# A change to a kernel

A Trainium2 kernel in raw Bass. Each change is traced through the code before it is run; then its result is given, and at the end why.

## The inputs

From the reference program:

~~~python
D_MODEL = 1024
BATCH = 1
SEQ = 256
DEPTH = 2
HEAD_DIM = 64
N_BRANCH = 4
ROPE_THETA = 500000.0
PARTIAL_ROT = HEAD_DIM // 4
Q_BLOCK = 128
NORM_EPS = 1e-6
DSA_HEADS = 4
IDX_HEADS = 8
IDX_DIM = 32
IDX_ROT = IDX_DIM // 4
DSA_TOPK_MAX = 256
SB_HEADS = 4
MOBA_HEADS = 4
MOBA_BLOCK = 256
MOBA_TOPK = 3
MOBA_Q_BLOCK = 64
MLA_HEADS = 4
MLA_Q_RANK = 256
MLA_KV_RANK = 128
MLA_NOPE = 64
MLA_ROPE = 32
MLA_V = 64
BRANCH_WIDTH = 4 * HEAD_DIM
D_FF = 4 * D_MODEL
IN_WIDTHS = (
    DSA_HEADS * HEAD_DIM, DSA_HEADS * HEAD_DIM, DSA_HEADS * HEAD_DIM,
    IDX_HEADS * IDX_DIM, IDX_DIM, IDX_HEADS,
    SB_HEADS * HEAD_DIM, SB_HEADS * HEAD_DIM, SB_HEADS * HEAD_DIM,
    MOBA_HEADS * HEAD_DIM, MOBA_HEADS * HEAD_DIM, MOBA_HEADS * HEAD_DIM,
    MLA_Q_RANK, MLA_KV_RANK, MLA_ROPE,
    N_BRANCH * D_MODEL,
)
N_IN = sum(IN_WIDTHS)
kernel_name = 'hybrid_gated_sparse_sb_moba_mla'
_drawn_inputs = setup_inputs
def setup_inputs(seed: int = 0) -> dict:
    key = jax.random.key(seed)
    ks = jax.random.split(key, 14)
    f32 = jnp.float32
    def nrm(k, shape, scale):
        return jax.random.normal(k, shape, f32) * scale
    return {
        'x': nrm(ks[0], (BATCH, SEQ, D_MODEL), 1.0),
        'norm_mix': 1.0 + nrm(ks[1], (DEPTH, D_MODEL), 0.05),
        'w_in': nrm(ks[2], (DEPTH, D_MODEL, N_IN), D_MODEL ** -0.5),
        'b_gate': nrm(ks[3], (DEPTH, N_BRANCH, D_MODEL), 0.1),
        'mla_q_norm': 1.0 + nrm(ks[4], (DEPTH, MLA_Q_RANK), 0.05),
        'mla_kv_norm': 1.0 + nrm(ks[5], (DEPTH, MLA_KV_RANK), 0.05),
        'w_uq': nrm(ks[6], (DEPTH, MLA_Q_RANK, MLA_HEADS * (MLA_NOPE + MLA_ROPE)), MLA_Q_RANK ** -0.5),
        'w_ukv': nrm(ks[7], (DEPTH, MLA_KV_RANK, MLA_HEADS * (MLA_NOPE + MLA_V)), MLA_KV_RANK ** -0.5),
        'w_branch': nrm(ks[8], (DEPTH, N_BRANCH, BRANCH_WIDTH, D_MODEL), BRANCH_WIDTH ** -0.5),
        'w_out': nrm(ks[9], (DEPTH, D_MODEL, D_MODEL), D_MODEL ** -0.5),
        'norm_mlp': 1.0 + nrm(ks[10], (DEPTH, D_MODEL), 0.05),
        'w_up': nrm(ks[11], (DEPTH, D_MODEL, D_FF), D_MODEL ** -0.5),
        'w_down': nrm(ks[12], (DEPTH, D_FF, D_MODEL), D_FF ** -0.5),
        'norm_final': 1.0 + nrm(ks[13], (D_MODEL,), 0.05),
    }
def setup_inputs(seed=0):
    import zlib
    import numpy as np
    out = dict(_drawn_inputs(seed))
    spreads = {}
    factors = {'mla_q_norm': 8.0, 'mla_kv_norm': 4.388}
    for name, (base, spread) in spreads.items():
        noise = np.random.default_rng([zlib.crc32(name.encode()), seed]).standard_normal(out[name].shape)
        drawn = base * np.exp(spread * noise) if base else spread * noise
        out[name] = jnp.asarray(drawn.astype(out[name].dtype))
    for name, factor in factors.items():
        out[name] = (out[name] * factor).astype(out[name].dtype)
    return out
~~~

## The kernel

This version passes the check below. Parts that the changes do not touch are left out, as marked.

~~~python
from contextlib import ExitStack
import concourse.bass as bass
from concourse import mybir
DEPTH, SEQ, D_MODEL, D_FF = 2, 256, 1024, 4096
P = 128
TT = SEQ // P
KT = D_MODEL // P
HEAD_DIM, N_BRANCH, HEADS = 64, 4, 4
IDX_HEADS, IDX_DIM, IDX_TOP = 8, 32, SEQ // 4
MLA_Q, MLA_KV, MLA_NOPE, MLA_ROPE = 256, 128, 64, 32
MLA_QK = MLA_NOPE + MLA_ROPE
# ... lines 12 to 21 stand in the diff
CHUNKS += [("out", half, kh) for half in range(2) for kh in range(2)]
CHUNKS += [("up", 0)] + [x for j in range(15) for x in (("up", j + 1), ("down", j))] + [("down", 15)]
NCH = len(CHUNKS)
CW = 2048
# ... lines 26 to 35 stand in the diff
    SMALL_AT.append(SMALL_AT[-1] + P * chunk_width(_c))
CONSTS = dict(ident=128, negsuf=128, negones=128, causal=128, past=128, rope=TT * 56, num=2)
CONST_AT, CONST_W = {}, 0
for _n, _w in CONSTS.items():
# ... lines 40 to 42 left out
GAIN_MIX, GAIN_MLP, GAIN_Q, GAIN_KV, GAIN_W = 0, 1024, 2048, 2304, 2432
def psum_plan():
    jobs, fills = {}, [0] * 8
    def add(job, bank):
# ... lines 47 to 55 stand in the diff
    stream += [("h2T", q) for q in range(4)]
# ... lines 57 to 63 stand in the diff
    for n, name in enumerate(["sq", "ik", "ckv", "sk", "cq", "iq", "mq", "mk", "mlaq0", "mlaq1", "mlak0", "mlak1"]):
        add(("T", name), 4 + n % 4)
    for qt in (1, 0):
        for r in range(4):
            add(("idx", qt, r), 4 + r)
    add(("T", "dq"), 6)
    add(("T", "dk"), 7)
    for s in range(16):
        add(("S", s), 4 + s % 2)
        if s >= 4:
            add(("PT", s), 6)
        if s % 2:
            add(("O", s // 2), 7)
    return jobs, fills
JOBS, FILLS = psum_plan()
def used_plan():
    plan, count = [], 0
# ... lines 81 to 87 stand in the diff
            b, turn = JOBS[fills]
            plan.append([b, turn + 1, FILLS[b]])
    return [(b, n, count if b is None else per) for b, n, per in plan], count
USED_BY, CHUNKS_USED = used_plan()
SQUARES, NORMED = 12, 12
NORMS, ROPES, POOL_LINKS, ACT_LINKS = 8, 6, 6 + 2 * 4 + 4, 8
def build(nc, x, w_small, w_big, gains, gate_bias, consts, out):
# ... lines 95 to 97 left out
    with ctx:
        def sb(name, shape, dt=F32, where=ctx):
            return where.enter_context(nc.sbuf_tensor(name, shape, dt))
        def sem(name):
            return ctx.enter_context(nc.semaphore(name))
        x_sb = sb("x_sb", [P, TT, D_MODEL])
# ... lines 104 to 112 left out
        aT_hi = sb("aT_hi", [P, KT, SEQ], F32R)
        aT_lo = sb("aT_lo", [P, KT, SEQ], F32R)
# ... lines 115 to 138 left out
        sqT, skT, mqT, mkT, dqT, dkT, iqT = (piece(n) for n in range(7))
        ikT = qk_region[:, 14 * 256:15 * 256]
# ... lines 141 to 144 left out
        with ExitStack() as first:
            zq = sb("zq", [P, TT, ZW], where=first)
# ... lines 147 to 149 left out
            ik_rep = sb("ik_rep", [P, TT, 4, IDX_DIM], where=first)
# ... lines 151 to 159 left out
        bank = [ctx.enter_context(nc.psum_tensor(f"bank{n}", [P, 512], F32)) for n in range(8)]
        def const(name, a=0, b=None):
            at = CONST_AT[name]
# ... lines 163 to 201 left out
        def wait_drained(e, l, job, more=0):
            b, turn = JOBS[job]
            e.wait_ge(drained[b], l * FILLS[b] + ONE + turn + 1 + more)
        def wait_empty(e, l, job, more=0):
            b, turn = JOBS[job]
            e.wait_ge(drained[b], l * FILLS[b] + ONE + turn + more)
        def wait_read(e, l, jobs, empty=None):
# ... lines 209 to 217 left out
        def wait_chunk_used(e, l, c, more=0):
            if CHUNKS[c][0] == "down" and CHUNKS[c][1] == FF_STEPS - 1:
                wait_filled(e, l, ("down", 1, 1))
                return
            signal, count, per_layer = USED_BY[c % NCH]
            e.wait_ge(chunk_used if signal is None else filled[signal],
# ... lines 224 to 229 left out
        def bank_of(job):
            return bank[JOBS[job][0]]
        def filled_of(job):
            return filled[JOBS[job][0]]
# ... lines 234 to 240 left out
            return ap.rearrange("p (a t) -> p a t", t=SEQ)
        SB_KIND, MOBA_KIND, MLA_KIND, DSA_KIND = range(4)
        def head_scale(s):
            return float(MLA_QK) ** -0.5 if s // 4 == MLA_KIND else 1.0
# ... lines 245 to 257 stand in the diff
            job = ("uq", tt)
            wait_filled(e, l, job)
            if tt == 0:
                e.activation(q_cat[:, tt, :], bank_of(job)[:, 0:384], ACT.Copy).then_inc(drained_of(job), 1)
            else:
                e.tensor_copy(q_cat[:, tt, :], bank_of(job)[:, 0:384]).then_inc(drained_of(job), 1)
        def evac_ukv(e, l, tt):
            job = ("ukv", tt)
            wait_filled(e, l, job)
            kv = bank_of(job)[:, :].rearrange("p (h d) -> p h d", h=HEADS)
# ... lines 268 to 277 left out
        def _(sp):
            def load(l, c):
# ... lines 280 to 284 left out
                else:
                    sp.dma_start(stage[:, c % RING, :], w_big[l, c - C_GATE, :, :]).then_inc(loaded[c % RING], 16)
            def load_mix_gain(l):
                sp.dma_start(gain[:, 0:GAIN_MLP], gains[l, 0:GAIN_MLP].partition_broadcast(P)).then_inc(mix_loaded, 16)
            def load_gains(l):
                sp.dma_start(gain[:, GAIN_MLP:], gains[l, GAIN_MLP:].partition_broadcast(P)).then_inc(gains_loaded, 16)
# ... lines 291 to 313 left out
        def _(pool):
# ... lines 315 to 332 left out
            def rope(l, name, src, heads, half, tab, dst=None, copies=1):
                x1, x2 = src[:, :, :, 0:half], src[:, :, :, half:2 * half]
                cos = rope_tab[:, :, tab:tab + half].unsqueeze(2).to_broadcast([P, TT, heads, half])
                sin = rope_tab[:, :, tab + half:tab + 2 * half].unsqueeze(2).to_broadcast([P, TT, heads, half])
                n = TT * heads * half
                tmp = [rope_tmp[:, k, 0:n].rearrange("p (t h d) -> p t h d", t=TT, h=heads) for k in range(4)]
                pool.wait_ge(roped, l * ROPES + ONE + list(ROPE_LINK).index(name))
                pool.tensor_tensor(tmp[0], x1, cos, ALU.mult)
                pool.tensor_tensor(tmp[1], x2, sin, ALU.mult)
                pool.tensor_tensor(tmp[2], x2, cos, ALU.mult)
                pool.tensor_tensor(tmp[3], x1, sin, ALU.mult).then_inc(pool_link, 1)
                pool.wait_ge(pool_link, l * POOL_LINKS + ROPE_LINK[name] + 1)
                if copies > 1:
                    tmp = [t.to_broadcast([P, TT, copies, half]) for t in tmp]
                d = src if dst is None else dst
                pool.tensor_tensor(d[:, :, :, 0:half], tmp[0], tmp[1], ALU.subtract)
                pool.tensor_tensor(d[:, :, :, half:2 * half], tmp[2], tmp[3], ALU.add).then_inc(roped, 1)
            def group_there(l, g):
                for tt in range(TT):
                    wait_drained(pool, l, (*g, tt))
            def heads_of(a, n, dim):
                return zq[:, :, a:a + n * dim].rearrange("p t (h d) -> p t h d", d=dim)
            with pool.Fori(0, DEPTH) as l:
                for tt in range(TT):
# ... lines 357 to 377 stand in the diff
                    if k >= 4:
                        pool.wait_ge(pool_sums, l * 8 + k - 3)
                    m = qk_region[:, 512 * (k % 4):512 * (k % 4) + 512]
                    pool.tensor_tensor(m, m, product[:, k % 3, :], ALU.add).then_inc(pool_sums, 1)
# ... lines 382 to 386 left out
        def _(act):
            def split_hi(l, c, i=None):
                n, more = (chunk_width(c), 0) if i is None else (CW, i * (1 if CHUNKS[c - RING][0] == "up" else 3))
                act.wait_ge(loaded[c % RING], (l * (NCH // RING) + c // RING + 1 + (0 if i is None else i * 2)) * 16)
                wait_chunk_used(act, l, c - RING, more)
                act.activation(w_hi[:, c % RING, 0:n], stage[:, c % RING, 0:n], ACT.Copy).then_inc(hi_ready, 1)
            def x_squares(l, n, after):
                for half in range(2):
                    wait_drained(act, l, after(n % 2, half))
                    cols = slice(512 * half, 512 * half + 512)
# ... lines 397 to 403 stand in the diff
                job = (name, q)
                wait_filled(act, l, job)
                act.activation(a_tiles(aT_hi, q), four(bank_of(job)), ACT.Copy).then_inc(a_hi_ready, 1)
            def evac_group(l, g):
                job = ("group", g, 0)
                wait_filled(act, l, job)
                b = bank_of(job)
                for k, (dst, src) in enumerate(group_pieces(g, 0, b)):
                    last = act.activation(dst, src, ACT.Copy)
                last.then_inc(drained_of(job), 1)
            def evac_t(l, name, dst, rows=P, scale=1.0):
                job = ("T", name)
                wait_filled(act, l, job)
                act.activation(dst, two(bank_of(job)[0:rows, :]), ACT.Copy, scale=scale).then_inc(drained_of(job), 1)
            def c_hi(l, name, a, n):
                job = ("T", name)
                wait_filled(act, l, job)
                act.activation(cT_hi[:, a:a + n, :], two(bank_of(job)[:, 0:256 * n]), ACT.Copy).then_inc(c_hi_ready, 1)
# ... lines 422 to 432 left out
            def head_start(l, s):
                S, pr = bank_of(("S", s)), probs[:, s % 2, :]
                if s // 4 == SB_KIND:
# ... lines 436 to 438 left out
                    act.activation(pr, pr, ACT.Exp, scale=-1.0).then_inc(act_link, 1)
                    act.wait_ge(act_link, l * ACT_LINKS + 2 * s + 2)
                    act.activation(pr, pr, ACT.Ln, bias=1.0).then_inc(ln_ready, 1)
                else:
                    act.wait_ge(negmax_ready, l * 12 + s - 3)
                    for qt, (a, b) in enumerate(((0, 128), (128, 384))):
                        last = act.activation(pr[:, a:b], S[:, a:b], ACT.Exp, bias=negmax[:, s % 2, qt:qt + 1],
                                              scale=head_scale(s), accum_out=rowsum[:, s % 2, qt:qt + 1])
                    last.then_inc(drained_of(("S", s)), 1)
            def gate_logits(l, j):
                job = ("gate", j)
                wait_filled(act, l, job)
                for f in range(2):
                    last = act.activation(gates[:, j, 256 * f:256 * f + 256], bank_of(job)[:, 256 * f:256 * f + 256],
# ... lines 453 to 459 left out
            def o_hi(l, p):
                wait_head_done(act, l, 2 * p + 1)
                act.activation(oT_hi[:, p, :], bank_of(("O", p))[:, 0:256], ACT.Copy).then_inc(o_hi_ready, 1)
            for tt in range(TT):
                act.dma_start(x_sb[:, tt, :], x[0, P * tt:P * tt + P, :]).then_inc(x_loaded, 16)
            act.dma_start(cst[:, :], consts).then_inc(consts_loaded, 16)
            act.dma_start(gain[:, 0:GAIN_MLP], gains[0, 0:GAIN_MLP].partition_broadcast(P)).then_inc(mix_loaded, 16)
            with act.Fori(0, DEPTH) as l:
                split_hi(l, 0)
                for tt in range(TT):
                    x_squares(l, tt, lambda tt, half: ("down", tt, half))
                    if tt == 0:
                        split_hi(l, 1)
# ... lines 473 to 500 stand in the diff
                    if c == 14:
                        evac_ukv(act, l, 0)
# ... lines 503 to 509 stand in the diff
                    for r in range(4):
                        job = ("idx", qt, r)
                        n = 4 * (1 - qt) + r
                        wait_filled(act, l, job)
# ... lines 514 to 516 left out
                        act.activation(rel[:, n % 2, 0:w], bank_of(job)[:, 0:w], ACT.Relu,
                                       scale=float(IDX_DIM) ** -0.5).then_inc(drained_of(job), 1)
                evac_t(l, "dq", dqT, scale=0.125)
# ... lines 520 to 553 left out
                def mlp(k, i=None):
# ... lines 555 to 557 left out
                    act.activation(act_sq[:, k % 3, :], bank_of(job)[:, :], ACT.Relu).then_inc(relu_ready, 1)
# ... lines 559 to 573 left out
        def _(dve):
# ... lines 575 to 589 left out
            def split_lo(l, c, i=None):
                n, more = (chunk_width(c), 0) if i is None else (CW, i * 6)
                dve.wait_ge(hi_ready, l * NCH + c + 1 + more)
                dve.tensor_tensor(w_lo[:, c % RING, 0:n], stage[:, c % RING, 0:n],
                                  w_hi[:, c % RING, 0:n].bitcast(F32), ALU.subtract).then_inc(lo_ready, 1)
            def residual(l, tt, half, job):
                wait_filled(dve, l, job)
                xs = x_sb[:, tt, 512 * half:512 * half + 512]
                dve.tensor_tensor(xs, bank_of(job)[:, :], xs, ALU.add).then_inc(drained_of(job), 1)
            def x_norm(l, n, gain_at):
                dve.wait_ge(rstd_ready, l * NORMS + n + 1)
                for half in range(2):
                    cols = slice(512 * half, 512 * half + 512)
                    dve.scalar_tensor_tensor(xn[:, n % 2, cols], x_sb[:, n % 2, cols], rstd[:, n:n + 1],
                                             gain[:, gain_at + 512 * half:gain_at + 512 * half + 512],
                                             ALU.mult, ALU.mult).then_inc(normed_ready, 1)
            def add_and_norm(l, name, jobs, first, gain_at, n, c=None):
                early = name == "h2T"
                for tt, half in ((0, 0), (1, 0), (0, 1)) if early else ((0, 0), (0, 1)):
                    residual(l, tt, half, jobs(tt, half))
                x_norm(l, first, gain_at)
                if not early:
                    residual(l, 1, 0, jobs(1, 0))
                if name is not None:
                    for q in range(2):
                        a_lo(l, name, q, n)
                residual(l, 1, 1, jobs(1, 1))
                if c is not None:
                    split_lo(l, c)
                x_norm(l, first + 1, gain_at)
                if name is not None:
                    for q in (2, 3):
                        a_lo(l, name, q, n)
            def c_norm_of(l, n, tt, at, to, width, gain_at):
                dve.wait_ge(rstd_ready, l * NORMS + n + 1)
                dve.scalar_tensor_tensor(c_norm[:, tt, to:to + width], zq[:, tt, at:at + width], rstd[:, n:n + 1],
                                         gain[:, gain_at:gain_at + width], ALU.mult, ALU.mult)\
                   .then_inc(normed_ready, 1)
            def a_lo(l, name, q, n):
                job = (name, q)
                dve.wait_ge(a_hi_ready, l * 12 + n + q + 1)
                dve.tensor_tensor(a_tiles(aT_lo, q), four(bank_of(job)), a_tiles(aT_hi, q).bitcast(F32),
                                  ALU.subtract).then_inc(drained_of(job), 1)
            def evac_group(l, g):
                job = ("group", g, 1)
                wait_filled(dve, l, job)
                for dst, src in group_pieces(g, 1, bank_of(job)):
                    last = dve.tensor_copy(dst, src)
                last.then_inc(drained_of(job), 1)
            def evac_t(l, name, dst, rows=P, w=512):
                job = ("T", name)
                wait_filled(dve, l, job)
                src = bank_of(job)[0:rows, 0:w]
                dve.tensor_copy(dst, two(src) if w == 512 else src).then_inc(drained_of(job), 1)
            def c_lo(l, name, a, n):
                job = ("T", name)
                dve.wait_ge(c_hi_ready, l * 2 + (1 if name == "ckv" else 2))
# ... lines 647 to 671 left out
            def index_mask():
# ... lines 673 to 675 left out
                dve.tensor_tensor(dsa_mask[:, 256:384], score[1][:, 256:384], causal, ALU.add).then_inc(mask_ready, 1)
# ... lines 677 to 691 left out
            def softplus(l, s):
                dve.wait_ge(ln_ready, l * 4 + s + 1)
                dve.scalar_tensor_tensor(probs[:, s % 2, :], bank_of(("S", s))[:, 0:384], 0.0, probs[:, s % 2, :],
                                         ALU.max, ALU.add).then_inc(probs_ready, 1)
# ... lines 696 to 699 left out
            def merge(l, n, q):
# ... lines 701 to 704 left out
                if n == 0:
                    dve.tensor_tensor(m, bank_of(job)[:, :], g, ALU.mult).then_inc(drained_of(job), 1)
# ... lines 707 to 710 left out
                dve.tensor_tensor(product[:, k % 3, :], bank_of(job)[:, :], g, ALU.mult).then_inc(drained_of(job), 1)
                if n == N_BRANCH - 1:
                    wait_drained(dve, l, job)
                    dve.wait_ge(pool_sums, l * 8 + 4 + q + 1)
                    dve.tensor_tensor(m, m, product[:, k % 3, :], ALU.add).then_inc(merged_ready, 1)
            def merged_lo(l, q):
                dve.wait_ge(a_hi_ready, l * 12 + 4 + q + 1)
                dve.tensor_tensor(aT_lo[:, 2 * q:2 * q + 2, :], merged[:, 2 * q:2 * q + 2, :],
                                  aT_hi[:, 2 * q:2 * q + 2, :].bitcast(F32), ALU.subtract)\
                   .then_inc(merged_lo_ready, 1)
            with dve.Fori(0, DEPTH) as l:
                dve.sem_clear(dve_link)
                split_lo(l, 0)
                dve.wait_ge(mix_loaded, l * 16 + 16)
# ... lines 725 to 757 stand in the diff
                        evac_ukv(dve, l, 1)
# ... lines 759 to 765 stand in the diff
                evac_t(l, "dk", dkT)
                for s in range(16):
                    if s >= 4:
                        head_max(l, s)
# ... lines 770 to 779 left out
                    split_lo(l, C_GATE + s + 2)
                for n in range(N_BRANCH):
# ... lines 782 to 785 left out
                    if n < N_BRANCH - 1:
                        split_lo(l, C_BRANCH + n + 2)
                    for q in range(1, 4):
                        merge(l, n, q)
                        if n == N_BRANCH - 1 and q >= 2:
                            merged_lo(l, q - 2)
                for q in (2, 3):
                    merged_lo(l, q)
                split_lo(l, C_BRANCH + 5)
                for k in range(3):
                    split_lo(l, C_OUT + k + 2)
                add_and_norm(l, "h2T", lambda tt, half: ("out", half, tt), 6, GAIN_MLP, 8, c=C_MLP + 1)
                split_lo(l, C_MLP + 2)
                def mlp(k, i=None):
                    more = 0 if i is None else i
                    job = ("up", k)
                    dve.wait_ge(relu_ready, l * FF_STEPS + k + 1 + 3 * more)
                    dve.scalar_tensor_tensor(act_sq[:, k % 3, :], bank_of(job)[:, :], 0.0, act_sq[:, k % 3, :],
                                             ALU.max, ALU.mult).then_inc(drained_of(job), 1)
                    if C_MLP + 3 + 2 * k < NCH:
                        split_lo(l, C_MLP + 3 + 2 * k, i)
# ... lines 807 to 809 left out
                    if C_MLP + 4 + 2 * k < NCH:
                        split_lo(l, C_MLP + 4 + 2 * k, i)
# ... lines 812 to 820 left out
        def _(pe):
# ... lines 822 to 826 left out
            def wait_chunk(l, c, i=None):
                pe.wait_ge(lo_ready, l * NCH + RING + c + 1 + (0 if i is None else i * 6))
            def weights(c, width):
                n = chunk_width(c)
                return [w[:, c % RING, 0:n].rearrange("p (k f) -> p k f", f=width) for w in (w_hi, w_lo)]
            def x_transposes(l, name, n, tt, later=0):
                for q in (2 * tt, 2 * tt + 1):
                    job = (name, q)
                    pe.wait_ge(normed_ready, l * NORMED + NORMED * later + n + q + 1)
                    wait_empty(pe, l, job, FILLS[JOBS[job][0]] * later)
                    for k in range(4):
                        at = P * (4 * (q % 2) + k)
# ... lines 839 to 859 stand in the diff
            def latent(l, c, name, width, first, n):
                hi, lo = weights(c, width)
                wait_chunk(l, c)
                for tt in range(TT):
                    job = (name, tt)
                    wait_read(pe, l, [("T", "cq" if name == "uq" else "ckv")], empty=job)
                    t = slice(P * tt, P * tt + P)
                    for k in range(n):
                        last = products(bank_of(job)[:, 0:width], cT_hi[:, first + k, t], cT_lo[:, first + k, t],
                                        hi[:, k, :], lo[:, k, :], k == 0, k == n - 1)
                    last.then_inc(filled_of(job), 1)
            def transposes(l, name, blocks):
                job = ("T", name)
                wait_empty(pe, l, job)
                for n, block_of in enumerate(blocks):
                    for tt in range(TT):
                        src = block_of(tt)
                        last = pe.transpose(bank_of(job)[0:src.shape[1], 256 * n + P * tt:256 * n + P * tt + P], src, ident)
                last.then_inc(filled_of(job), 1)
            def z_blocks(at, n=2):
                return [lambda tt, a=at + P * k: zq[:, tt, a:a + P] for k in range(n)]
            def wait_group(l, g):
                for tt in range(TT):
                    wait_drained(pe, l, ("group", g, tt))
            def index_products(l):
                pe.wait_ge(roped, l * ROPES + ONE + 3)
                for qt in (1, 0):
                    w = P * (qt + 1)
                    for r in range(4):
                        job = ("idx", qt, r)
                        wait_read(pe, l, [("T", "iq"), ("T", "ik")] if (qt, r) == (1, 0) else [], empty=job)
                        rows = slice(32 * r, 32 * r + 32)
# ... lines 892 to 894 left out
                        last.then_inc(filled_of(job), 1)
            def head_operands(s):
                kind, h = s // 4, s % 4
# ... lines 898 to 900 left out
                rows = slice(64 * (h % 2), 64 * (h % 2) + 64)
                return q[rows, h // 2, :], k[rows, h // 2, :]
            def head_logits(l, s):
                job = ("S", s)
                S, (q, k) = bank_of(job), head_operands(s)
                kind = s // 4
# ... lines 907 to 928 left out
                last.then_inc(filled_of(job), 1)
            def head_turn(l, s):
# ... lines 931 to 943 left out
                last.then_inc(filled_of(job), 1)
            def head_values(l, s):
                kind, h = s // 4, s % 4
                job = ("O", s // 2)
                wait_read(pe, l, [("S", s) if kind == SB_KIND else ("PT", s)], empty=job if s % 2 == 0 else None)
                v = v_mla if kind == MLA_KIND else values[:, :, {SB_KIND: 0, MOBA_KIND: 1, DSA_KIND: 2}[kind], :]
                cols = slice(64 * h, 64 * h + 64)
                o = bank_of(job)[64 * (s % 2):64 * (s % 2) + 64, :]
                pT = probsT[:, s % 2, :]
                pe.matmul(o[:, 0:256], v[:, 0, cols], pT[:, 0:256], start=True, stop=False)
                pe.matmul(o[:, 128:256], v[:, 1, cols], pT[:, 256:384], start=False, stop=True)\
                  .then_inc(filled_of(job) if s % 2 else first_of_pair, 1)
            def one_tile(c, dst, a_hi, a_lo, k_tiles, tile):
                cols = slice(P * tile, P * tile + P)
                hi, lo = weights(c, chunk_width(c) // k_tiles)
                for k in range(k_tiles):
                    pe.matmul(dst, hi[:, k, cols], a_lo[:, k, :], start=k == 0, stop=False)
                    pe.matmul(dst, hi[:, k, cols], a_hi[:, k, :], start=False, stop=False)
                    last = pe.matmul(dst, lo[:, k, cols], a_hi[:, k, :], start=False, stop=k == k_tiles - 1)
                return last
            def two_tiles(c, job, a_hi, a_lo, k_tiles, first):
                for f in range(2):
                    last = one_tile(c, bank_of(job)[:, 256 * f:256 * f + 256], a_hi, a_lo, k_tiles, first + f)
                last.then_inc(filled_of(job), 1)
            x_transposes(0, "hT", 0, 0)
            with pe.Fori(0, DEPTH) as l:
# ... lines 970 to 978 stand in the diff
                    elif CHUNKS[c][0] == "uq":
# ... lines 980 to 995 stand in the diff
                    if c == 12:
                        pe.wait_ge(roped, l * ROPES + ONE + 3)
                        transposes(l, "iq", z_blocks(IQ))
                    if c == 14:
                        pe.wait_ge(roped, l * ROPES + ONE + 4)
                        transposes(l, "mq", z_blocks(MQ))
                        transposes(l, "mk", z_blocks(MK))
                pe.wait_ge(roped, l * ROPES + ONE + 5)
                for tt in range(TT):
                    wait_drained(pe, l, ("ukv", tt))
# ... lines 1006 to 1011 left out
                transposes(l, "dq", z_blocks(DQ))
                transposes(l, "dk", z_blocks(DK))
                for s in range(16):
                    head_logits(l, s)
                    wait_chunk(l, C_GATE + s)
# ... lines 1017 to 1030 left out
                def out_product(c, tt, kk):
                    _, half, kh = CHUNKS[c]
# ... lines 1033 to 1036 left out
                    if k == KT - 1:
                        last.then_inc(filled_of(job), 1)
# ... lines 1039 to 1041 left out
                for c in (C_OUT, C_OUT + 1):
                    wait_chunk(l, c)
                    for kk in range(4):
                        if kk % 2 == 0:
                            pe.wait_ge(merged_lo_ready, l * 4 + 2 * (c - C_OUT) + kk // 2 + 1)
                        for tt in range(TT):
                            last = out_product(c, tt, kk)
                    if c == C_OUT:
                        last.then_inc(chunk_used, 1)
                for tt in range(TT):
                    wait_empty(pe, l, ("out", 1, tt))
                    for c in (C_OUT + 2, C_OUT + 3):
                        if tt == 0:
                            wait_chunk(l, c)
                        for kk in range(4):
                            if (tt, c, kk) == (1, C_OUT + 3, 2):
                                x_transposes(l, "h2T", 8, 0)
                            last = out_product(c, tt, kk)
                        if tt == 1 and c == C_OUT + 2:
# ... lines 1061 to 1067 stand in the diff
                def down_part(j, tt, half):
                    c = C_MLP + 2 + 2 * j if j < FF_STEPS - 1 else NCH - 1
                    hi, lo = weights(c, D_MODEL)
                    job = ("down", tt, half)
                    for k in range(2):
                        t = slice(256 * k + P * tt, 256 * k + P * tt + P)
                        cols = slice(512 * half, 512 * half + 512)
                        last = products(bank_of(job)[:, :], uT_hi[:, j % 3, t], uT_lo[:, j % 3, t],
                                        hi[:, k, cols], lo[:, k, cols], j == 0 and k == 0, j == FF_STEPS - 1 and k == 1)
                    if j == FF_STEPS - 1:
                        last.then_inc(filled_of(job), 1)
                    elif (tt, half) == (1, 1):
                        last.then_inc(chunk_used, 1)
                def wait_down(j, i=None):
                    wait_chunk(l, C_MLP + 2 + 2 * j if j < FF_STEPS - 1 else NCH - 1, i)
                    pe.wait_ge(u_lo_ready, l * FF_STEPS + j + 1 + (0 if i is None else 3 * i))
                def down(j, i=None):
                    wait_down(j, i)
# ... lines 1086 to 1106 stand in the diff
                        up(j + 1, i)
                        down(j, i)
                up(14)
                down(13)
                up(15)
                for tt in range(TT):
                    for j in (14, 15):
                        if tt == 0:
                            wait_down(j)
                        for half in range(2):
                            if (tt, j, half) == (1, 15, 1):
                                x_transposes(l, "hT", 0, 0, later=1)
                            down_part(j, tt, half)
_SHAPES = ["x", "w_small", "w_big", "gains", "gate_bias", "consts"]
def kernel(**inputs):
    import numpy as np
    import concourse.bacc as bacc
    from concourse.bass_utils import run_bass_kernel_spmd
    w = {k: np.asarray(v) for k, v in inputs.items()}
    f32 = np.float32
    def tiles(a):
        return a.reshape(-1, P, a.shape[1]).transpose(1, 0, 2).reshape(P, -1)
    w_small = np.empty((DEPTH, SMALL_AT[-1]), f32)
    w_big = np.empty((DEPTH, NCH - C_GATE, P, CW), f32)
# ... lines 1131 to 1138 stand in the diff
                a = w["w_ukv"][l]
            elif kind == "gate":
                a = w["w_in"][l, :, GATE0 + 256 * n[0]:GATE0 + 256 * n[0] + 256]
            elif kind == "branch":
                a = w["w_branch"][l, PROJ_ORDER[n[0]]]
            elif kind == "out":
                a = w["w_out"][l, 512 * n[1]:512 * n[1] + 512, 512 * n[0]:512 * n[0] + 512]
            elif kind == "up":
# ... lines 1147 to 1149 left out
            if c < C_GATE:
                w_small[l, SMALL_AT[c]:SMALL_AT[c + 1]] = tiles(a).ravel()
            else:
                w_big[l, c - C_GATE] = tiles(a)
    gains = np.empty((DEPTH + 1, GAIN_W), f32)
    bias = np.empty((DEPTH + 1, P, 32), f32)
# ... lines 1156 to 1183 left out
        args.append(nc.dram_tensor(name, a.shape, mybir.dt.from_np(a.dtype), kind="ExternalInput").ap())
# ... lines 1185 to 1188 left out
~~~

## The check

Each version is built for the chip and then run in the instruction-level simulator with its race detector on. The run must end, and the outputs must be finite and agree with the reference within bounds. A version can fail by a data race, a semaphore race, a deadlock, NaN or inf, wrong values, a read of memory that it has not written, or a refusal by the build. The simulator fills memory that was never written with NaN and refuses most reads of bytes that still belong to an earlier tile.

## Change 1, to the kernel above

~~~diff
--- before.py
+++ after.py
@@ -12,10 +12,13 @@
 NORM_EPS, ROPE_THETA = 1e-6, 500000.0
 BW = HEADS * HEAD_DIM
 GATE0 = 3016
-GROUPS = [(1024, 296), (2856, 160), (2344, 512), (1320, 512), (512, 512), (1832, 512), (0, 512)]
+GROUPS = [((1024, 296), (2856, 160)), ((2344, 512),), ((1320, 512),), ((512, 512),), ((1832, 512),), ((0, 512),)]
+GROUP_W = [sum(w for _, w in parts) for parts in GROUPS]
 IK, IW, SQ, CKV, KR, CQ, SK, IQ, MQ, MK, DQ, DK, ZW = 0, 32, 40, 296, 424, 456, 712, 968, 1224, 1480, 1736, 1992, 2248
-CHUNKS = [("group", g, half) for g in range(6) for half in range(2)] + [("uq",), ("ukv",)]
-CHUNKS += [("group", 6, 0), ("group", 6, 1)]
+QUARTERS = 4
+CHUNKS = [("group", 0, quarter) for quarter in range(QUARTERS)]
+CHUNKS += [("group", g, half) for g in range(1, 5) for half in range(2)] + [("uq",), ("ukv",)]
+CHUNKS += [("group", 5, 0), ("group", 5, 1)]
 CHUNKS += [("gate", j) for j in range(16)]
 PROJ_ORDER = [1, 2, 3, 0]
 CHUNKS += [("branch", n) for n in range(N_BRANCH)]
@@ -26,10 +29,12 @@
 C_GATE, C_BRANCH, C_OUT, C_MLP = 16, 32, 36, 40
 RING = 3
 FF_STEPS = D_FF // 256
+def parts_of(g):
+    return QUARTERS if g == 0 else 2
 def chunk_width(c):
     kind = CHUNKS[c]
     if kind[0] == "group":
-        return 4 * GROUPS[kind[1]][1]
+        return GROUP_W[kind[1]] * KT // parts_of(kind[1])
     return {"uq": 2 * HEADS * MLA_QK, "ukv": HEADS * 2 * MLA_NOPE}.get(kind[0], CW)
 SMALL_AT = [0]
 for _c in range(C_GATE):
@@ -47,9 +52,9 @@
         jobs[job] = (bank, fills[bank])
         fills[bank] += 1
     stream = [("hT", q) for q in range(4)]
-    for g in range(6):
+    for g in range(5):
         stream += [("group", g, 0), ("group", g, 1)]
-    stream += [("uq", 0), ("uq", 1), ("ukv", 0), ("ukv", 1), ("group", 6, 0), ("group", 6, 1)]
+    stream += [("uq", 0), ("uq", 1), ("ukv", 0), ("ukv", 1), ("group", 5, 0), ("group", 5, 1)]
     stream += [("gate", j) for j in range(16)]
     stream += [("proj", n, q) for n in range(N_BRANCH) for q in range(4)]
     stream += [("out", half, tt) for half in range(2) for tt in range(TT)]
@@ -57,7 +62,7 @@
     for n, job in enumerate(stream):
         add(job, n % 4)
     for j in range(FF_STEPS):
-        add(("up", j), (2, 3, 0)[j % 3])
+        add(("up", j), j % 3)
     for tt in range(TT):
         for half in range(2):
             add(("down", tt, half), 4 + 2 * tt + half)
@@ -81,7 +86,7 @@
     for kind in CHUNKS:
         fills = {"group": ("group", *kind[1:2], 1), "uq": ("uq", 1), "ukv": ("ukv", 1), "gate": kind,
                  "branch": ("proj", kind[-1], 3), "out": ("out", *kind[1:2], 1), "up": kind}.get(kind[0])
-        if fills is None or (kind[0] in ("group", "out") and kind[2] == 0):
+        if fills is None or (kind[0] in ("group", "out") and kind[2] < (parts_of(kind[1]) if kind[0] == "group" else 2) - 1):
             count += kind != ("down", FF_STEPS - 1)
             plan.append([None, count, None])
         else:
@@ -245,13 +250,11 @@
         def group_pieces(g, tt, b):
             if g == 0:
                 rep = b[:, 8:IDX_DIM].unsqueeze(1).to_broadcast([P, 4, IDX_DIM - 8])
-                return [(ik_rep[:, tt, :, 8:IDX_DIM], rep), (zq[:, tt, IK:IK + 296], b[:, 0:296])]
-            if g == 1:
-                return [(zq[:, tt, CKV:CKV + 160], b[:, 0:160])]
-            if g in (5, 6):
-                at = MQ if g == 5 else DQ
+                return [(ik_rep[:, tt, :, 8:IDX_DIM], rep), (zq[:, tt, IK:IK + GROUP_W[0]], b[:, 0:GROUP_W[0]])]
+            if g in (4, 5):
+                at = MQ if g == 4 else DQ
                 return [(zq[:, tt, at:at + 512], b[:, :])]
-            v, at, first = {2: (1, CQ, True), 3: (0, SK, False), 4: (2, IQ, True)}[g]
+            v, at, first = {1: (1, CQ, True), 2: (0, SK, False), 3: (2, IQ, True)}[g]
             a, c = (0, 256) if first else (256, 0)
             return [(values[:, tt, v, :], b[:, a:a + 256]), (zq[:, tt, at:at + 256], b[:, c:c + 256])]
         def evac_uq(e, l, tt):
@@ -357,21 +360,20 @@
                     norm_factor(l, tt)
                 group_there(l, ("group", 0))
                 rope(l, "ik", heads_of(IK, 1, IDX_DIM), 1, 4, 16, dst=ik_rep, copies=4)
-                group_there(l, ("group", 1))
                 rope(l, "kr", heads_of(KR, 1, MLA_ROPE), 1, 16, 24,
                      dst=k_cat[:, :, :].rearrange("p t (h d) -> p t h d", h=HEADS)[:, :, :, MLA_NOPE:MLA_QK], copies=4)
                 for n in (2, 3):
                     norm_factor(l, n)
                 for n in (4, 5):
                     norm_factor(l, n)
+                group_there(l, ("group", 3))
+                rope(l, "iq", heads_of(IQ, IDX_HEADS, IDX_DIM), IDX_HEADS, 4, 16)
                 group_there(l, ("group", 4))
-                rope(l, "iq", heads_of(IQ, IDX_HEADS, IDX_DIM), IDX_HEADS, 4, 16)
-                group_there(l, ("group", 5))
                 rope(l, "m", heads_of(MQ, 8, HEAD_DIM), 8, 8, 0)
                 group_there(l, ("uq",))
                 rope(l, "mlaq", q_cat[:, :, :].rearrange("p t (h d) -> p t h d", h=HEADS)[:, :, :, MLA_NOPE:MLA_QK],
                      HEADS, 16, 24)
-                group_there(l, ("group", 6))
+                group_there(l, ("group", 5))
                 rope(l, "d", heads_of(DQ, 8, HEAD_DIM), 8, 8, 0)
                 for k in range(8):
                     wait_drained(pool, l, ("proj", 1 + k // 4, k % 4))
@@ -397,7 +399,7 @@
                     act.activation(junk[n % 2][:, cols], x_sb[:, n % 2, cols], ACT.Square, scale=D_MODEL ** -0.5,
                                    accum_out=sumsq[:, n, half:half + 1]).then_inc(squares_ready, 1)
             def c_squares(l, n, tt, at, width):
-                wait_drained(act, l, ("group", 1 if at == CKV else 2, tt))
+                wait_drained(act, l, ("group", 0 if at == CKV else 1, tt))
                 act.activation(small_junk[n - 2][:, 0:width], zq[:, tt, at:at + width], ACT.Square,
                                scale=float(width) ** -0.5, accum_out=sumsq[:, n, 0:1]).then_inc(squares_ready, 1)
             def a_hi(l, name, q):
@@ -473,28 +475,24 @@
                     for q in (2 * tt, 2 * tt + 1):
                         a_hi(l, "hT", q)
                 for c in range(C_GATE):
-                    if c == 2:
+                    if c == 4:
                         evac_group(l, 0)
-                    if c == 4:
+                        for tt in range(TT):
+                            c_squares(l, 2 + tt, tt, CKV, MLA_KV)
+                    if c == 6:
+                        evac_t(l, "sq", sqT, scale=0.125)
                         evac_group(l, 1)
                         for tt in range(TT):
-                            c_squares(l, 2 + tt, tt, CKV, MLA_KV)
-                    if c == 5:
-                        evac_t(l, "sq", sqT, scale=0.125)
-                    if c == 6:
+                            c_squares(l, 4 + tt, tt, CQ, MLA_Q)
+                    if c == 8:
+                        c_hi(l, "ckv", 2, 1)
                         evac_group(l, 2)
-                        for tt in range(TT):
-                            c_squares(l, 4 + tt, tt, CQ, MLA_Q)
-                    if c == 7:
-                        c_hi(l, "ckv", 2, 1)
-                    if c == 8:
-                        evac_group(l, 3)
                     if c == 9:
                         c_hi(l, "cq", 0, 2)
                     if c == 10:
+                        evac_group(l, 3)
+                    if c == 12:
                         evac_group(l, 4)
-                    if c == 12:
-                        evac_group(l, 5)
                     if c == 13:
                         evac_uq(act, l, 0)
                         evac_t(l, "iq", iqT)
@@ -503,7 +501,7 @@
                     if c == 15:
                         evac_t(l, "mq", mqT, scale=0.125)
                     split_hi(l, c + 2)
-                evac_group(l, 6)
+                evac_group(l, 5)
                 for h in range(2):
                     evac_t(l, f"mlaq{h}", mla_qT[0:MLA_QK, 2 * h:2 * h + 2, :], rows=MLA_QK)
                 for qt in (1, 0):
@@ -725,33 +723,29 @@
                 add_and_norm(l, "hT", lambda tt, half: ("down", tt, half), 0, GAIN_MIX, 0, c=1)
                 dve.wait_ge(gains_loaded, l * 32 + 32)
                 for c in range(C_GATE):
-                    if c == 2:
+                    if c == 4:
                         evac_group(l, 0)
-                    if c == 3:
                         for tt in range(TT):
                             wait_drained(dve, l, ("group", 0, tt))
                         dve.tensor_scalar(idx_w[:, :, :], zq[:, :, IW:IW + 8], float(IDX_HEADS) ** -0.5, None, ALU.mult)
-                    if c == 4:
-                        evac_group(l, 1)
-                    if c == 5:
-                        evac_t(l, "ik", ikT, w=256)
+                    if c == 6:
                         for tt in range(TT):
                             c_norm_of(l, 2 + tt, tt, CKV, MLA_Q, MLA_KV, GAIN_KV)
-                    if c == 6:
-                        evac_group(l, 2)
+                        evac_group(l, 1)
+                        evac_t(l, "ik", ikT, w=256)
                     if c == 7:
                         for tt in range(TT):
                             c_norm_of(l, 4 + tt, tt, CQ, 0, MLA_Q, GAIN_Q)
+                    if c == 8:
+                        evac_group(l, 2)
                         c_lo(l, "ckv", 2, 1)
-                    if c == 8:
-                        evac_group(l, 3)
                     if c == 9:
                         evac_t(l, "sk", skT)
                         c_lo(l, "cq", 0, 2)
                     if c == 10:
+                        evac_group(l, 3)
+                    if c == 12:
                         evac_group(l, 4)
-                    if c == 12:
-                        evac_group(l, 5)
                     if c == 13:
                         evac_uq(dve, l, 1)
                     if c == 14:
@@ -759,7 +753,7 @@
                     if c == 15:
                         evac_t(l, "mk", mkT)
                     split_lo(l, c + 2)
-                evac_group(l, 6)
+                evac_group(l, 5)
                 for h in range(2):
                     evac_t(l, f"mlak{h}", mla_kT[0:MLA_QK, 2 * h:2 * h + 2, :], rows=MLA_QK)
                 index_scores(l)
@@ -839,21 +833,21 @@
                         last = pe.transpose(bank_of(job)[:, P * k:P * k + P], xn[:, tt, at:at + P], ident)
                     last.then_inc(filled_of(job), 1)
             def group_part(l, c, tt):
-                _, g, half = CHUNKS[c]
-                width = GROUPS[g][1]
+                _, g, part = CHUNKS[c]
+                width, per_part = GROUP_W[g], KT // parts_of(g)
                 hi, lo = weights(c, width)
                 if tt == 0:
                     wait_chunk(l, c)
                 job = ("group", g, tt)
-                if half == 0:
+                if part == 0:
                     wait_empty(pe, l, job)
                 if g == 0:
-                    wait_drained(pe, l, ("hT", 2 * tt + half))
-                for kk in range(4):
-                    k, t = 4 * half + kk, slice(P * tt, P * tt + P)
+                    wait_drained(pe, l, ("hT", 2 * tt + part // 2))
+                for kk in range(per_part):
+                    k, t = per_part * part + kk, slice(P * tt, P * tt + P)
                     last = products(bank_of(job)[:, 0:width], aT_hi[:, k, t], aT_lo[:, k, t],
                                     hi[:, kk, :], lo[:, kk, :], k == 0, k == KT - 1)
-                if half == 1:
+                if part == parts_of(g) - 1:
                     last.then_inc(filled_of(job), 1)
                 elif tt == 1:
                     last.then_inc(chunk_used, 1)
@@ -970,9 +964,9 @@
                 for tt in range(TT):
                     if tt == 1:
                         x_transposes(l, "hT", 0, 1)
-                    for c in range(2):
+                    for c in range(QUARTERS - 1):
                         group_part(l, c, tt)
-                for c in range(2, C_GATE):
+                for c in range(QUARTERS - 1, C_GATE):
                     if CHUNKS[c][0] == "group":
                         for tt in range(TT):
                             group_part(l, c, tt)
@@ -980,16 +974,16 @@
                         latent(l, c, "uq", HEADS * MLA_QK, 0, 2)
                     else:
                         latent(l, c, "ukv", HEADS * 2 * MLA_NOPE, 2, 1)
-                    if c == 4:
+                    if c == 5:
                         wait_group(l, 0)
                         transposes(l, "sq", z_blocks(SQ))
                         pe.wait_ge(roped, l * ROPES + ONE + 1)
                         transposes(l, "ik", [lambda tt: ik_rep[:, tt, :, :].rearrange("p r d -> p (r d)")])
-                    if c == 6:
+                    if c == 7:
                         pe.wait_ge(normed_ready, l * NORMED + 6)
                         transposes(l, "ckv", [lambda tt: c_norm[:, tt, MLA_Q:MLA_Q + MLA_KV]])
                     if c == 8:
-                        wait_group(l, 3)
+                        wait_group(l, 2)
                         transposes(l, "sk", z_blocks(SK))
                         pe.wait_ge(normed_ready, l * NORMED + 8)
                         transposes(l, "cq", [lambda tt, a=P * k: c_norm[:, tt, a:a + P] for k in range(2)])
@@ -1061,7 +1055,7 @@
                             last.then_inc(chunk_used, 1)
                 def up(j, i=None):
                     more = 0 if i is None else i
-                    c = C_MLP - 1 + 2 * j
+                    c = C_MLP if j == 0 else C_MLP - 1 + 2 * j
                     wait_chunk(l, c, i)
                     wait_empty(pe, l, ("up", j), more)
                     two_tiles(c, ("up", j), aT_hi, aT_lo, KT, 0)
@@ -1086,21 +1080,11 @@
                     for tt in range(TT):
                         for half in range(2):
                             down_part(j, tt, half)
-                for tt in range(TT):
-                    if tt == 1:
-                        x_transposes(l, "h2T", 8, 1)
-                    for j in range(2):
-                        if tt == 0:
-                            wait_chunk(l, C_MLP + j)
-                            wait_empty(pe, l, ("up", j))
-                        for q in (2 * tt, 2 * tt + 1):
-                            wait_drained(pe, l, ("h2T", q))
-                        t = slice(P * tt, P * tt + P)
-                        for f in range(2):
-                            last = one_tile(C_MLP + j, bank_of(("up", j))[:, 256 * f + P * tt:256 * f + P * tt + P],
-                                            aT_hi[:, :, t], aT_lo[:, :, t], KT, f)
-                        if tt == 1:
-                            last.then_inc(filled_of(("up", j)), 1)
+                x_transposes(l, "h2T", 8, 1)
+                for q in range(4):
+                    wait_drained(pe, l, ("h2T", q))
+                up(0)
+                up(1)
                 down(0)
                 with pe.Fori(0, 4) as i:
                     for j in (1, 2, 3):
@@ -1131,8 +1115,9 @@
     for l in range(DEPTH):
         for c, (kind, *n) in enumerate(CHUNKS):
             if kind == "group":
-                first, width = GROUPS[n[0]]
-                a = w["w_in"][l, 512 * n[1]:512 * n[1] + 512, first:first + width]
+                rows = D_MODEL // parts_of(n[0])
+                a = np.concatenate([w["w_in"][l, rows * n[1]:rows * n[1] + rows, first:first + width]
+                                    for first, width in GROUPS[n[0]]], axis=1)
             elif kind == "uq":
                 a = w["w_uq"][l]
             elif kind == "ukv":
~~~

### Trace

1. The hunks in order.
 - `GROUPS`/`GROUP_W`/`CHUNKS`: groups 0 and 1 merge into one of width 456, cut into four quarters. The other groups renumber to 1..5.
 - `parts_of`, `chunk_width`: widths of the `stage`, `w_hi` and `w_lo` slots.
 - `psum_plan`: the stream loses two fills, and `up` moves to banks `j % 3`.
 - `used_plan`: which signal frees a ring slot.
 - `group_pieces`, pool `group_there` and `c_squares`: renumbered.
 - ACT and DVE loops over `c`: evacuations and the CKV norms move to other trips.
 - PE `group_part`: part instead of half, with `chunk_used` increments.
 - PE start: three chunks under the `tt` loop instead of two, and transposes at shifted trips.
 - PE `up` and the MLP start: the split pass becomes `up(0)`, `up(1)`.
 - Host packing: rows per part and a concatenation.

2. Chunk list. Quarters take c = 0..3, groups 1..4 take c = 4..11, uq is 12, ukv is 13, and group 5 takes 14 and 15. The total is 16, so `C_GATE = 16` still holds. Quarter width is 456 * 8 / 4 = 912, within CW = 2048. The host packs `rows = 1024 / 4 = 256`, which is 2 k-tiles of 456 columns, also 912. `per_part = 2` gives k = 0..7 over the parts. Widths agree.

3. Merged columns. Part (1024, 296) gives 0..295 and (2856, 160) gives 296..455, matching IK = 0 and CKV = 296 with KR = 424. One copy of 456 lands in `zq` at 0..455. A 456-column fp32 output is 1824 bytes, inside a 2 KiB bank. The Trainium skill limits one matmul's output to one bank, and this keeps to it.

4. Banks. The stream is now 4 + 10 + 4 + 2 + 16 + 16 + 4 + 4 = 60, so the h2T fills at 56..59 take banks 0..3. `up(0)` on bank 0 follows h2T 0 there, and `up(1)` on bank 1 follows h2T 1. Bank 2 has h2T 2 and then `up(2)`. The order in the plan matches the order of the fills: h2T first, then ups. `wait_empty` in `up` covers reuse. Inside `Fori(0, 4)`, one trip runs three ups, one per bank, so `more = i` adds one per bank. This holds.

5. `used_plan`. For group 0, `kind[2] < 3` sends quarters 0..2 to `chunk_used` with counts 1, 2, 3, and quarter 3 to the bank of `("group", 0, 1)`. On PE, `elif tt == 1: last.then_inc(chunk_used, 1)` fires for c = 0, 1, 2 in that order during the second pass. Counts and order agree.

6. PE start, layer 0. Before the loop: `x_transposes(0, "hT", 0, 0)`, filling hT 0 and 1. Inside: `for tt in range(TT): if tt == 1: x_transposes(l, "hT", 0, 1)`, then `for c in range(QUARTERS - 1): group_part(l, c, tt)`. For tt = 0 this runs c = 0, 1, 2, and each executes `wait_chunk(l, c)` because `if tt == 0`. Only after c = 2 at tt = 0 does PE reach the transposes that fill hT 2 and 3. Question: can chunk 2 be split before those transposes exist?

7. ACT side. The order is `split_hi(l, 0)`; tt = 0: `x_squares`, `split_hi(l, 1)`, `a_hi` for q = 0, 1; tt = 1: `x_squares`, `a_hi` for q = 2, 3. Only then comes the loop `for c in range(C_GATE)`, whose first trip ends in `split_hi(l, c + 2)`, which is `split_hi(l, 2)`. `a_hi` for q = 2 begins with `wait_filled(act, l, job)` for `("hT", 2)`. That fill comes from PE's `x_transposes(l, "hT", 0, 1)`. So ACT cannot split chunk 2 until PE has passed the tt = 0 products.

8. DVE side. The order is `split_lo(l, 0)`, then `add_and_norm(..., c=1)`. Inside it: `x_norm` for tile 0, `a_lo` for q = 0, 1, `split_lo(l, 1)`, `x_norm` for tile 1, then `a_lo` for q = 2, 3. `a_lo` for q = 2 waits `a_hi_ready >= l * 12 + 3`, which needs the third ACT `a_hi`. `split_lo(l, 2)` sits at the end of trip c = 0, after all of that. So DVE waits on the same fill.

9. PE's wait for chunk 2 is `pe.wait_ge(lo_ready, l * NCH + RING + c + 1 ...)`, at l = 0 a value of 3 + 2 + 1 = 6. The initial value of `lo_ready` is in lines left out. It can be bounded from the old code: tt = 0, c = 1 waited for 5, while DVE had given only two increments before its `a_lo` for q = 2. That code ran, so the start was at least 3. A start of 4 or more would let PE read chunk 1 before it was split, as nothing else on PE waits for it. With start 3, DVE's two splits bring the count to 5, and 6 needs `split_lo(l, 2)`.

10. Closing the cycle, at l = 0:
 - PE is at tt = 0, c = 2, waiting `lo_ready >= 6`.
 - That increment is DVE's `split_lo(l, 2)`, behind `a_lo("hT", 2)`, which waits `a_hi_ready >= 3`.
 - That increment is ACT's `a_hi("hT", 2)`, waiting for the fill of `("hT", 2)`.
 - That fill is PE's `x_transposes(l, "hT", 0, 1)`, behind the wait in the first line.

 The Trainium skill gives each engine its own instruction stream, meeting others only through semaphores. No printed queue reaches past its wait here, and the ring has three slots, so room is not the obstacle. The old `range(2)` needed only chunks 0 and 1, both split ahead of the second tile's transposes.

11. Remaining places, briefly. The evacuation of group 0 at c == 4 on ACT comes after `split_hi` for chunks up to 5. Chunk 5 reuses chunk 2's slot, which `chunk_used` count 3 frees, so nothing there waits on group 0's evacuation. The `c_norm` and `ckv` waits, `NORMED + 6` and `+ 8`, keep their order: CKV norms first, CQ second. The MLP start issues `x_transposes(l, "h2T", 8, 1)` and waits for all four h2T drains before `up(0)`. Chunks `C_MLP` and `C_MLP + 1` are split by DVE independently of `up`, with `split_lo(C_MLP + 1)` inside `add_and_norm` ahead of `x_norm` 1. No further fault is seen in these lines.

12. Weighing. The cycle in step 10 arises in the first layer on every schedule, before any group product of the second tile. No data race or wrong value has a chance to appear first. The forecast is a deadlock between PE, ACT and DVE at the third quarter of group 0.

Verdict before the run: it deadlocks (chance of passing: 3 in 100).

### Result

The version deadlocked.

~~~text
DeadlockException: Deadlock detected!
simulate(): machine quiescent with 8 timeline(s) still parked — deadlock:
  Core 0: ACT waits for PE, PE waits for DVE, DVE waits for ACT.
  The program has branches, so an instruction said to be still to come may never run.
  Core 0: ACT is stuck at I-891 (Activation, kernel.py:408): filled2 (Sem112) is 1 and must be >= 2. PE I-2653 (Matmult, kernel.py:833) would add 1, but comes 12 instructions after I-5531, where PE is stuck; 16 more instructions would add to it.
  Core 0: PE is stuck at I-5531 (FusedRegOps, just before kernel.py:818): lo_ready (Sem108) is 5 and must be >= 6. DVE I-1706 (TensorTensor, kernel.py:591) adds 1 on each pass of its loop, and DVE is stuck in that loop at I-1761; 53 more instructions would add to it.
  Core 0: DVE is stuck at I-1761 (TensorTensor, kernel.py:629): a_hi_ready (Sem129) is 2 and must be >= 3. ACT I-871 (Activation, kernel.py:408) adds 1 on each pass of its loop, and ACT is stuck in that loop at I-891; 11 more instructions would add to it.
  Core 0: PL is stuck at I-5471 (FusedRegOps, just before kernel.py:343): drained0 (Sem118) is 2 and must be >= 3. ACT I-920 (Activation, kernel.py:414) would add 1, but comes 13 instructions after I-891, where ACT is stuck; 17 more instructions would add to it.
  Core 0: SP is stuck at I-5417 (FusedRegOps, just before kernel.py:287): lo_ready (Sem108) is 5 and must be >= 6. DVE I-1706 (TensorTensor, kernel.py:5
~~~

## Trying a fix

Step 10 of the trace found this cycle. ACT needs `filled2` at 2, PE needs `lo_ready` at 6, and DVE needs `a_hi_ready` at 3. A repair must keep chunk 2 out of the pass before the second tile's transposes; both PE ranges must move their boundary to 2 together.

~~~diff
--- before.py
+++ after.py
@@ -965,7 +965,7 @@
                     if tt == 1:
                         x_transposes(l, "hT", 0, 1)
-                    for c in range(QUARTERS - 1):
+                    for c in range(2):
                         group_part(l, c, tt)
-                for c in range(QUARTERS - 1, C_GATE):
+                for c in range(2, C_GATE):
                     if CHUNKS[c][0] == "group":
                         for tt in range(TT):
~~~

PE now reaches the fills of ("hT", 2) and ("hT", 3) after chunks 0 and 1, so ACT and DVE can go on to split chunk 2. Each quarter still runs once per tile in accumulation order, and `chunk_used` still rises for chunks 0, 1, 2 in turn. The remaining risk is a second fault, hidden so far, in the moved evacuations or the new MLP start; their printed waits agree with the bank plan. Chance of passing: 88 in 100.

The patched version passed the check.

The run confirms that chunks 0 and 1 alone before the second tile's transposes break the cycle, and the check found no second fault; the patched version was not run on a chip. It cures the fault. It gives up the third quarter's place in the first-tile pass. "A repair must keep chunk 2 out" is too strong: by the code, `group_part(l, 2, 0)` could follow those transposes directly, or ACT and DVE could split chunk 2 earlier.

## Why change 1 failed

An engine may wait only for work that does not depend on what it issues after that wait. The rule comes from the code and the message. The parent's `range(2)` kept to it: both of its chunks were split ahead of the second tile's `a_hi` and `a_lo`. The Trainium skill's overview page gives engines separate instruction streams that meet through semaphores, so a chip would hang too; not run there.

The trace in hindsight. Steps 6 to 10 decided it, and they hold. The values recount: `lo_ready` 3 + 2 + 1 = 6, `a_hi_ready` 0 + 0 + 2 + 1 = 3, and 4 + 10 + 4 + 2 + 16 + 16 + 4 + 4 = 60 for the stream.

Step 9 inferred a start of 3 for `lo_ready`, which is set in left-out lines, from the old code's wait and DVE's order; the message's 5, with two splits done, confirms it. The patched version keeps the merged group, the bank plan and the MLP start, and its pass bears out for the simulator what steps 2 to 5 and 11 say of them.

To carry over. When a loop over weight chunks is widened on one engine ahead of work that other engines wait for, check that every added chunk is prepared before those engines reach that wait, not only that the ring has a slot for it.
